# GpSimd instruction ordering, index columns for the MoE gather and scatter, and placement of the final-norm weight load

A Trainium2 kernel in raw Bass, reviewed for correctness before it was run.

## The reference

~~~python
import math
import jax, jax.numpy as jnp
from jax import lax
import numpy as np
D_MODEL = 1024
BATCH = 1
SEQ = 1024
DEPTH = 1
DEC_BATCH = 8
DEC_SEQ = 8
PAST_LEN = 8192
PAGE_SIZE = 128
D_MIX = D_MODEL
D_S5 = D_MIX // 2
D_LRU = D_MIX - D_S5
S5_GROUP = 16
S5_GROUPS = D_S5 // S5_GROUP
S5_STATE = 64
LRU_HEADS = 8
LRU_HEAD_DIM = D_LRU // LRU_HEADS
CONV_W = 4
LRU_C = 8.0
N_MEM = 256
XA_HEADS = 4
XA_HEAD_DIM = D_MODEL // XA_HEADS
N_EXPERT_GROUPS = 4
EXPERTS_PER_GROUP = 8
N_EXPERTS = N_EXPERT_GROUPS * EXPERTS_PER_GROUP
TOP_K_IN_GROUP = 2
D_FF_EXPERT = D_MODEL // 4
EPS = 1e-6
kernel_name = "hymba_s5_rglru_hiermoe_step"
def _rmsnorm(x, g):
    xf = x.astype(jnp.float32)
    y = xf * lax.rsqrt(jnp.mean(xf * xf, axis=-1, keepdims=True) + EPS)
    return (y * g.astype(jnp.float32)).astype(x.dtype)
def _complex_diag_combine(e1, e2):
    a1r, a1i, b1r, b1i = e1
    a2r, a2i, b2r, b2i = e2
    return (a2r * a1r - a2i * a1i,
            a2r * a1i + a2i * a1r,
            a2r * b1r - a2i * b1i + b2r,
            a2r * b1i + a2i * b1r + b2i)
def _real_diag_combine(e1, e2):
    a1, b1 = e1
    a2, b2 = e2
    return a2 * a1, a2 * b1 + b2
def _s5(u, h0_re, h0_im, lam_re, lam_im, log_dt, b_re, b_im, c_re, c_im, d_skip, w_glu, b_glu):
    f32 = jnp.float32
    bsz, s, _ = u.shape
    uf = u.astype(f32).reshape(bsz, s, S5_GROUPS, S5_GROUP)
    lr = lam_re.astype(f32)
    li = lam_im.astype(f32)
    dt = jnp.exp(log_dt.astype(f32))[:, None]
    mag = jnp.exp(lr * dt)
    ab_re = mag * jnp.cos(li * dt)
    ab_im = mag * jnp.sin(li * dt)
    den = lr * lr + li * li
    nr = ab_re - 1.0
    f_re = (nr * lr + ab_im * li) / den
    f_im = (ab_im * lr - nr * li) / den
    br = b_re.astype(f32)
    bi = b_im.astype(f32)
    bb_re = f_re[..., None] * br - f_im[..., None] * bi
    bb_im = f_re[..., None] * bi + f_im[..., None] * br
    bu_re = jnp.einsum("bsgc,gnc->bsgn", uf, bb_re)
    bu_im = jnp.einsum("bsgc,gnc->bsgn", uf, bb_im)
    h0r = h0_re.astype(f32)
    h0i = h0_im.astype(f32)
    bu_re = bu_re.at[:, 0].add(ab_re * h0r - ab_im * h0i)
    bu_im = bu_im.at[:, 0].add(ab_re * h0i + ab_im * h0r)
    a_re = jnp.broadcast_to(ab_re, bu_re.shape)
    a_im = jnp.broadcast_to(ab_im, bu_im.shape)
    _, _, h_re, h_im = lax.associative_scan(_complex_diag_combine, (a_re, a_im, bu_re, bu_im), axis=1)
    y = (jnp.einsum("bsgn,gcn->bsgc", h_re, c_re.astype(f32))
         - jnp.einsum("bsgn,gcn->bsgc", h_im, c_im.astype(f32))
         + d_skip.astype(f32) * uf)
    y = jax.nn.gelu(y.reshape(bsz, s, D_S5)).astype(u.dtype)
    out = y * jax.nn.sigmoid(y @ w_glu + b_glu)
    return out, h_re[:, -1], h_im[:, -1]
def _rglru(xb, gb, h0, conv_buf, conv_w, conv_b, w_a, b_a, w_x, b_x, lam):
    f32 = jnp.float32
    bsz, s, _ = xb.shape
    xp = jnp.concatenate([conv_buf.astype(xb.dtype), xb], axis=1)
    xc = conv_b + xp[:, 0:s] * conv_w[0]
    for k in range(1, CONV_W):
        xc = xc + xp[:, k:k + s] * conv_w[k]
    new_buf = xp[:, s:]
    xcf = xc.astype(f32)
    xh = xcf.reshape(bsz, s, LRU_HEADS, LRU_HEAD_DIM)
    r = jax.nn.sigmoid(jnp.einsum("bshi,hij->bshj", xh, w_a.astype(f32)) + b_a.astype(f32)).reshape(bsz, s, D_LRU)
    ig = jax.nn.sigmoid(jnp.einsum("bshi,hij->bshj", xh, w_x.astype(f32)) + b_x.astype(f32)).reshape(bsz, s, D_LRU)
    log_a = -LRU_C * r * jax.nn.softplus(-lam.astype(f32))
    a = jnp.exp(log_a)
    b = jnp.sqrt(-jnp.expm1(2.0 * log_a)) * (ig * xcf)
    b = b.at[:, 0].add(a[:, 0] * h0.astype(f32))
    _, h = lax.associative_scan(_real_diag_combine, (a, b), axis=1)
    y = (h * jax.nn.gelu(gb.astype(f32))).astype(xb.dtype)
    return y, h[:, -1], new_buf
def _mem_kv(mem, g_mem, w_k, w_v):
    bsz = mem.shape[0]
    m = _rmsnorm(mem, g_mem)
    k = (m @ w_k).reshape(bsz, N_MEM, XA_HEADS, XA_HEAD_DIM)
    v = (m @ w_v).reshape(bsz, N_MEM, XA_HEADS, XA_HEAD_DIM)
    return k, v
def _cross_attend(x, mem_k, mem_v, g, w_q, w_o):
    bsz, s, _ = x.shape
    h = _rmsnorm(x, g)
    q = (h @ w_q).reshape(bsz, s, XA_HEADS, XA_HEAD_DIM).astype(jnp.float32)
    sc = jnp.einsum("bshd,bmhd->bhsm", q, mem_k.astype(jnp.float32)) * (XA_HEAD_DIM ** -0.5)
    p = jax.nn.softmax(sc, axis=-1)
    o = jnp.einsum("bhsm,bmhd->bshd", p, mem_v.astype(jnp.float32)).reshape(bsz, s, D_MODEL)
    return o.astype(x.dtype) @ w_o
def _hier_moe(x, g, w_group, w_expert, w_gate, w_up, w_down):
    f32 = jnp.float32
    bsz, s, _ = x.shape
    hf = _rmsnorm(x, g).reshape(bsz * s, D_MODEL)
    lg = (hf @ w_group).astype(f32)
    pg = jax.nn.softmax(lg, axis=-1)
    _, gsel = lax.top_k(lg, 1)
    g_onehot = jax.nn.one_hot(gsel[:, 0], N_EXPERT_GROUPS, dtype=f32)
    pg_sel = jnp.sum(pg * g_onehot, axis=-1, keepdims=True)
    le = (hf @ w_expert).astype(f32).reshape(-1, N_EXPERT_GROUPS, EXPERTS_PER_GROUP)
    le_sel = jnp.einsum("tge,tg->te", le, g_onehot)
    top_v, top_i = lax.top_k(le_sel, TOP_K_IN_GROUP)
    gate_w = jax.nn.softmax(top_v, axis=-1) * pg_sel
    expert_id = gsel * EXPERTS_PER_GROUP + top_i
    combine = jnp.sum(jax.nn.one_hot(expert_id, N_EXPERTS, dtype=f32) * gate_w[..., None], axis=1)
    act = jax.nn.silu(jnp.einsum("td,edf->tef", hf, w_gate)) * jnp.einsum("td,edf->tef", hf, w_up)
    out = jnp.einsum("tef,efd->td", act * combine[..., None].astype(act.dtype), w_down)
    return out.reshape(bsz, s, D_MODEL).astype(x.dtype)
def _layer(x, mem_k, mem_v, s5_re, s5_im, lru_h, lru_conv, w):
    h = _rmsnorm(x, w["g_mix"])
    proj = h @ w["w_in"]
    u_s5 = proj[..., :D_S5]
    x_lru = proj[..., D_S5:D_S5 + D_LRU]
    g_lru = proj[..., D_S5 + D_LRU:]
    y_s5, s5_re_n, s5_im_n = _s5(u_s5, s5_re, s5_im, w["s5_lam_re"], w["s5_lam_im"], w["s5_log_dt"],
                                 w["s5_b_re"], w["s5_b_im"], w["s5_c_re"], w["s5_c_im"], w["s5_d"],
                                 w["s5_w_glu"], w["s5_b_glu"])
    y_lru, lru_h_n, lru_conv_n = _rglru(x_lru, g_lru, lru_h, lru_conv, w["lru_conv_w"], w["lru_conv_b"],
                                        w["lru_w_a"], w["lru_b_a"], w["lru_w_x"], w["lru_b_x"], w["lru_lam"])
    x = x + jnp.concatenate([y_s5, y_lru], axis=-1) @ w["w_out"]
    x = x + _cross_attend(x, mem_k, mem_v, w["g_xa"], w["xa_w_q"], w["xa_w_o"])
    x = x + _hier_moe(x, w["g_moe"], w["moe_w_group"], w["moe_w_expert"], w["moe_w_gate"], w["moe_w_up"], w["moe_w_down"])
    return x, s5_re_n, s5_im_n, lru_h_n, lru_conv_n
def setup_inputs(seed: int = 0) -> dict:
    key = jax.random.key(seed)
    ks = iter(jax.random.split(key, 64))
    f32 = jnp.float32
    L = DEPTH
    def nrm(shape, scale):
        return scale * jax.random.normal(next(ks), shape, f32)
    n_idx = jnp.arange(S5_STATE, dtype=f32)
    a_c = jax.random.uniform(next(ks), (L, D_LRU), f32, 0.9, 0.999)
    a_base = a_c ** (1.0 / LRU_C)
    return {
        "x_prompt": nrm((BATCH, SEQ, D_MODEL), 1.0),
        "x_sample": nrm((DEC_BATCH, DEC_SEQ, D_MODEL), 1.0),
        "mem_prompt": nrm((BATCH, N_MEM, D_MODEL), 1.0),
        "cache_mem_k": nrm((L, DEC_BATCH, N_MEM, XA_HEADS, XA_HEAD_DIM), 1.0),
        "cache_mem_v": nrm((L, DEC_BATCH, N_MEM, XA_HEADS, XA_HEAD_DIM), 1.0),
        "state_s5_re": nrm((L, DEC_BATCH, S5_GROUPS, S5_STATE), 0.3),
        "state_s5_im": nrm((L, DEC_BATCH, S5_GROUPS, S5_STATE), 0.3),
        "state_lru_h": nrm((L, DEC_BATCH, D_LRU), 0.5),
        "state_lru_conv": nrm((L, DEC_BATCH, CONV_W - 1, D_LRU), 1.0),
        "g_mix": 1.0 + nrm((L, D_MODEL), 0.02),
        "w_in": nrm((L, D_MODEL, D_S5 + 2 * D_LRU), D_MODEL ** -0.5),
        "s5_lam_re": -0.5 + nrm((L, S5_GROUPS, S5_STATE), 0.01),
        "s5_lam_im": math.pi * n_idx + nrm((L, S5_GROUPS, S5_STATE), 0.01),
        "s5_log_dt": jax.random.uniform(next(ks), (L, S5_GROUPS), f32, math.log(1e-3), math.log(1e-1)),
        "s5_b_re": nrm((L, S5_GROUPS, S5_STATE, S5_GROUP), (2 * S5_GROUP) ** -0.5),
        "s5_b_im": nrm((L, S5_GROUPS, S5_STATE, S5_GROUP), (2 * S5_GROUP) ** -0.5),
        "s5_c_re": nrm((L, S5_GROUPS, S5_GROUP, S5_STATE), (2 * S5_STATE) ** -0.5),
        "s5_c_im": nrm((L, S5_GROUPS, S5_GROUP, S5_STATE), (2 * S5_STATE) ** -0.5),
        "s5_d": nrm((L, S5_GROUPS, S5_GROUP), 1.0),
        "s5_w_glu": nrm((L, D_S5, D_S5), D_S5 ** -0.5),
        "s5_b_glu": nrm((L, D_S5), 0.02),
        "lru_conv_w": nrm((L, CONV_W, D_LRU), CONV_W ** -0.5),
        "lru_conv_b": nrm((L, D_LRU), 0.02),
        "lru_w_a": nrm((L, LRU_HEADS, LRU_HEAD_DIM, LRU_HEAD_DIM), LRU_HEAD_DIM ** -0.5),
        "lru_b_a": nrm((L, LRU_HEADS, LRU_HEAD_DIM), 0.02),
        "lru_w_x": nrm((L, LRU_HEADS, LRU_HEAD_DIM, LRU_HEAD_DIM), LRU_HEAD_DIM ** -0.5),
        "lru_b_x": nrm((L, LRU_HEADS, LRU_HEAD_DIM), 0.02),
        "lru_lam": jnp.log(a_base) - jnp.log1p(-a_base),
        "w_out": nrm((L, D_MIX, D_MODEL), D_MIX ** -0.5),
        "g_xa": 1.0 + nrm((L, D_MODEL), 0.02),
        "g_mem": 1.0 + nrm((L, D_MODEL), 0.02),
        "xa_w_q": nrm((L, D_MODEL, D_MODEL), D_MODEL ** -0.5),
        "xa_w_k": nrm((L, D_MODEL, D_MODEL), D_MODEL ** -0.5),
        "xa_w_v": nrm((L, D_MODEL, D_MODEL), D_MODEL ** -0.5),
        "xa_w_o": nrm((L, D_MODEL, D_MODEL), D_MODEL ** -0.5),
        "g_moe": 1.0 + nrm((L, D_MODEL), 0.02),
        "moe_w_group": nrm((L, D_MODEL, N_EXPERT_GROUPS), D_MODEL ** -0.5),
        "moe_w_expert": nrm((L, D_MODEL, N_EXPERTS), D_MODEL ** -0.5),
        "moe_w_gate": nrm((L, N_EXPERTS, D_MODEL, D_FF_EXPERT), D_MODEL ** -0.5),
        "moe_w_up": nrm((L, N_EXPERTS, D_MODEL, D_FF_EXPERT), D_MODEL ** -0.5),
        "moe_w_down": nrm((L, N_EXPERTS, D_FF_EXPERT, D_MODEL), D_FF_EXPERT ** -0.5),
        "g_final": 1.0 + nrm((D_MODEL,), 0.02),
    }
def reference(x_prompt, x_sample, mem_prompt, cache_mem_k, cache_mem_v, state_s5_re, state_s5_im,
              state_lru_h, state_lru_conv, g_mix, w_in, s5_lam_re, s5_lam_im, s5_log_dt, s5_b_re, s5_b_im,
              s5_c_re, s5_c_im, s5_d, s5_w_glu, s5_b_glu, lru_conv_w, lru_conv_b, lru_w_a, lru_b_a, lru_w_x,
              lru_b_x, lru_lam, w_out, g_xa, g_mem, xa_w_q, xa_w_k, xa_w_v, xa_w_o, g_moe, moe_w_group,
              moe_w_expert, moe_w_gate, moe_w_up, moe_w_down, g_final):
    f32 = jnp.float32
    xp = x_prompt
    xs = x_sample
    mk_p, mv_p = [], []
    s5r_p, s5i_p, lh_p, lc_p = [], [], [], []
    s5r_s, s5i_s, lh_s, lc_s = [], [], [], []
    for l in range(DEPTH):
        w = {
            "g_mix": g_mix[l], "w_in": w_in[l],
            "s5_lam_re": s5_lam_re[l], "s5_lam_im": s5_lam_im[l], "s5_log_dt": s5_log_dt[l],
            "s5_b_re": s5_b_re[l], "s5_b_im": s5_b_im[l], "s5_c_re": s5_c_re[l], "s5_c_im": s5_c_im[l],
            "s5_d": s5_d[l], "s5_w_glu": s5_w_glu[l], "s5_b_glu": s5_b_glu[l],
            "lru_conv_w": lru_conv_w[l], "lru_conv_b": lru_conv_b[l], "lru_w_a": lru_w_a[l],
            "lru_b_a": lru_b_a[l], "lru_w_x": lru_w_x[l], "lru_b_x": lru_b_x[l], "lru_lam": lru_lam[l],
            "w_out": w_out[l], "g_xa": g_xa[l], "xa_w_q": xa_w_q[l], "xa_w_o": xa_w_o[l],
            "g_moe": g_moe[l], "moe_w_group": moe_w_group[l], "moe_w_expert": moe_w_expert[l],
            "moe_w_gate": moe_w_gate[l], "moe_w_up": moe_w_up[l], "moe_w_down": moe_w_down[l],
        }
        mk, mv = _mem_kv(mem_prompt, g_mem[l], xa_w_k[l], xa_w_v[l])
        zr = jnp.zeros((BATCH, S5_GROUPS, S5_STATE), f32)
        zh = jnp.zeros((BATCH, D_LRU), f32)
        zc = jnp.zeros((BATCH, CONV_W - 1, D_LRU), xp.dtype)
        xp, a1, a2, a3, a4 = _layer(xp, mk, mv, zr, zr, zh, zc, w)
        mk_p.append(mk)
        mv_p.append(mv)
        s5r_p.append(a1)
        s5i_p.append(a2)
        lh_p.append(a3)
        lc_p.append(a4)
        xs, b1, b2, b3, b4 = _layer(xs, cache_mem_k[l], cache_mem_v[l], state_s5_re[l], state_s5_im[l],
                                    state_lru_h[l], state_lru_conv[l], w)
        s5r_s.append(b1)
        s5i_s.append(b2)
        lh_s.append(b3)
        lc_s.append(b4)
    y_prompt = _rmsnorm(xp, g_final)
    y_sample = _rmsnorm(xs, g_final)
    return (y_prompt, y_sample,
            jnp.stack(mk_p), jnp.stack(mv_p),
            jnp.stack(s5r_p), jnp.stack(s5i_p), jnp.stack(lh_p), jnp.stack(lc_p),
            jnp.stack(s5r_s), jnp.stack(s5i_s), jnp.stack(lh_s), jnp.stack(lc_s))
_drawn_inputs = setup_inputs
def setup_inputs(seed=0):
    import zlib
    import numpy as np
    out = dict(_drawn_inputs(seed))
    spreads = {}
    factors = {'s5_lam_re': 17.917,
     's5_b_glu': 7.094,
     'lru_b_a': 8.0,
     'lru_b_x': 8.0,
     'g_xa': 5.526,
     'g_mem': 2.76,
     'g_final': 8.353,
     'g_moe': 2.685}
    for name, (base, spread) in spreads.items():
        noise = np.random.default_rng([zlib.crc32(name.encode()), seed]).standard_normal(out[name].shape)
        drawn = base * np.exp(spread * noise) if base else spread * noise
        out[name] = __import__('jax').numpy.asarray(drawn.astype(out[name].dtype))
    for name, factor in factors.items():
        out[name] = (out[name] * factor).astype(out[name].dtype)
    return out
~~~

## The kernel before

This version failed with a data race:

~~~text
RaceCondition: Serialization hazard (Pool instruction with Q7 core 4 writing SBUF partitions 64-79 then Pool instruction with Q7 core 0 writing SBUF partitions 64-79): the earlier instruction is Pool instruction #20 and engine Pool is only synchronized with Pool instructions through #19 when the current instruction issues; two Q7 cores both reading, or both writing, the same 16 SBUF partitions at the same time can corrupt data and hang the Pool engine (seen on trn2 hardware). Make the Pool engine wait for the earlier instruction's completion before it issues the current one.
Earlier instruction:
I-406 :  PL TensorScalarAffineSelect wait:S[pool_own]>=8 out=[dt.float32@arena_set+21120:[[50960, 128], [1, 128]]] in=[R[Pool_zero], dt.float32@arena_set+21120:[[50960, 128], [1, 128]]] base=0 pattern=[[1, 128]] channel_multiplier=-1 compare_op=AluOpType.is_gt fill_value=nan  update:S[pool_own]++1
Current instruction:
I-407 :  PL Memset out=[dt.float32@arena_set+3282832:[[50960, 64], [1, 2]]] mode=Const constant=0  update:S[pool_own]++1
~~~

Parts that the change does not touch are left out, as marked.

~~~python
import math
from contextlib import ExitStack
import concourse.bass as bass
from concourse import mybir
D = 1024
P = 128
KD = D // P
SEQ = 1024
NB, DS = 8, 8
TOK = SEQ + NB * DS
NT = (TOK + P - 1) // P
ROWS = [min(P, TOK - i * P) for i in range(NT)]
CHUNKS = [(0, 512), (512, 512), (1024, TOK - 1024)]
DH = 512
CT = DH // P
GRP, GC, GN = 32, 16, 64
GP = GRP // 2
L = 8
CK = SEQ // L
CS = CK + NB
NM = 256
MT = NM // P
XH, XD = 4, 256
NG, NE, FF = 4, 32, 256
EPS = 1e-6
TWO_PI = 2.0 * math.pi
PI_HI, PI_MID = 6.28125, 1.9350051879882812e-03
PI_LO = TWO_PI - PI_HI - PI_MID
ROUND = 12582912.0
VECS = [("g_mix", 8), ("g_mem", 8), ("g_xa", 8), ("g_moe", 8), ("s5_b_glu", 4), ("s5_d", 4),
        ("lru_conv_w", 16), ("lru_conv_b", 4), ("lru_b_a", 4), ("lru_b_x", 4), ("lru_lam", 4),
        ("state_lru_h", 32)]
COL, _at = {}, 0
for _n, _k in VECS:
    COL[_n] = _at
    _at += _k
NVEC = _at
SEMS = """x_in0 x_in1 x_in2 par_in lam_in bnat_in state_in gate_w_in win_in0 win_in1
wkv_in0 wkv_in1 wkv_in2 glu_in u_out u_in y_out y_in klag_out t_in
tp_full tp_free ta_full ta_free ma_full ma_free md_full md_free
act_own dve_own pool_own ident_ok std_ok xn_ok
dt_ok ang_ok trig_ok scal_ok bbar_ok gnat_ok g_read h_ok klag_ok wab_zero t_zero small_ok
par_ok spx_ok xc_ok gates_ok te_ok sqrt_arg sq_ok ylru_ok xc_read s_ok end_ok hs_ok ydc_ok yg_ok
kv_grp in_grp t_read gates_mm s_mm lru_ends kv_out small_out chunk_out ys5_ok
wout_in wq_in wo_in x_res0 x_res1 x_res2 sq2_ok xn2_ok xn2_st0 xn2_st1 mx_ok exp_ok pn_ok cache_in0 cache_in1
q_st wr_in consts_ok lg_ok gexp_ok edif_ok eexp_ok a_ok r48_ok ro_ok ctl_ok idx_ok
ew_in0 ew_in1 ew_in2 ew_in3 xg_clear xg_in0 xg_in1 t_full t_free gu_full silu_ok prod_ok ht_full htm_ok d_full ya_ok yd_done y_st0 y_st1
x_go xw_in xg_in xt_full xt_free xgu_full xsilu_ok xprod_ok xht_full xhtm_ok xd_full xya_ok xyd_ok xy_st gcol_ok scol_ok
f_in0 f_in1 f_in2 gf_in f_sum f_std f_out f_st0 f_st1 f_st2 fin_x"""
def hybrid_layer(nc, I, O, W):
    f32, i32, u32 = mybir.dt.float32, mybir.dt.int32, mybir.dt.uint32
    ALU, ACT, AX = mybir.AluOpType, mybir.ActivationFunctionType, mybir.AxisListType
    MUL, ADD, SUB = ALU.mult, ALU.add, ALU.subtract
    ctx = ExitStack()
    with ctx:
        def sb(name, shape, dt=f32):
            return ctx.enter_context(nc.sbuf_tensor(name, shape, dt))
        sem = {n: ctx.enter_context(nc.semaphore(n)) for n in SEMS.split()}
        bank = [ctx.enter_context(nc.psum_tensor(f"bank{b}", [P, 512], f32)) for b in range(8)]
        ident = sb("ident", [P, P])
        par = sb("par", [P, 232])
        convst = par[:, 136:232].rearrange("p (s k c) -> p s k c", s=NB, k=3)
        rstd = sb("rstd", [P, 12])
        ssq = sb("ssq", [P, 12])
        m4sp, m8sp, spt = sb("m4sp", [P, 4]), sb("m8sp", [P, 4]), sb("spt", [P, 24])
        zero1 = sb("zero1", [P, 2])
        sp7 = sb("sp7", [P, 7, GP])
        pw = sb("pw", [P, 2, L + 1, GP])
        h0t = sb("h0t", [P, 2, NB, GP])
        fin = sb("fin", [P, 2, NB, GP])
        finp = sb("finp", [P, 2, GP])
        lh = sb("lh", [P, 1 + NB, CT])
        lc = sb("lc", [P, 1 + NB, 3, CT])
        rank_a = sb("arena", [P, 50960])
        def reg(at, *shape):
            n = 1
            for s in shape:
                n *= s
            ap = rank_a[:, at:at + n]
            if len(shape) == 1:
                return ap
            names = "abcdef"[:len(shape)]
            return ap.rearrange(f"p ({' '.join(names)}) -> p {' '.join(names)}", **dict(zip(names, shape)))
        R_KT, R_V, R_HT, R_UT, R_GL, R_XL = 0, 2048, 4096, 12800, 17152, 21504
        R_H, R_G, R_WR, R_TMP = 25964, 30572, 34668, 42860
# ... lines 86 to 88 left out
        XLW = 3 + SEQ + NB * (3 + DS)
# ... lines 90 to 104 left out
        GH = 8
# ... lines 106 to 127 left out
        TP, TA, MA, MD = (0, 1), (6, 7), (2, 3), (4, 5)
# ... lines 129 to 131 left out
        TSPLIT = [(0, 3), (3, 6), (6, 8)]
        junk = reg(R_UT, D)
        ptmp2 = sb('ptmp2', [P, 96])
        st_flat = reg(R_HT + 4096, 2 * GP * CS)
        rot = [rot1, rot2]
        def tile_fills(n):
            return 1 + 2 * (n + 1) + (4 if n >= 5 else 0)
        HT_READY = [tile_fills(5), tile_fills(9), tile_fills(10)]
        G_TP0 = tile_fills(10) + 4
        MA_Q = 8 + 36 + 24 + 16 + 12 + 24
        MA_PV = MA_Q
        MA_R = MA_PV + 16 + NB + NT
        TP_XA = G_TP0 + 8 + 2
        TP_P = TP_XA + 2 * NT
        TP_S = TP_P + 16
        TP_M = TP_S + 5 * NB
        Y_TA0 = 8
        R_E2 = R_XL + NT * D
        xres = reg(R_XL, NT, D)
        wout = reg(R_HT, KD, D)
        h2 = reg(50960 - KD * TOK, KD, TOK)
        wq = reg(R_E2, KD, D)
        wo = reg(R_UT, KD, D)
        qq = ht
        xns = [reg(R_E2 + 8192 + D * s, D) for s in range(2)]
        junk2, junk3 = reg(R_E2 + 8192 + 2320, D), reg(R_E2 + 6144, D)
        cache = [reg(R_E2 + 4096 * s, 2, MT, D) for s in range(2)]
        prob = [reg(R_E2 + 8192 + 1024 * s, 4, NM) for s in range(2)]
        ptr = reg(R_E2 + 8192 + 2048, MT, 512)
        ktb = reg(R_E2 + 8192, KD, NM)
        probs = [reg(R_E2 + 8192 + 2048 + NM * s, NM) for s in range(2)]
        pts = reg(R_E2 + 8192 + 2560, MT, P)
        smx, srs = sb("smx", [P, 16]), sb("srs", [P, 16])
        wr = sb("wr", [P, KD, NG + NE])
        wcomb = sb("wcomb", [P, NT, 2])
        idxg, idxs = sb("idxg", [P, 48], u32), sb("idxs", [P, 48], u32)
        gcol, scol = sb("gcol", [P, 2], u32), sb("scol", [P, 2], u32)
        ctl = sb("ctl", [1, 20], i32)
        ones, tri, iota = (reg(R_UT + KD * D + P * j, P) for j in range(3))
        val = reg(R_UT + KD * D + 3 * P, NT, 2)
        lg = reg(R_E2 + 8192 + 2048, NT, NG + NE)
        R_M = 50960 - KD * TOK
        xgt = [reg(R_M + 1024 * s, KD, P) for s in range(2)]
        hsil = [reg(R_M + 2048 + FF * s, FF) for s in range(2)]
        hpr = [reg(R_M + 2560 + FF * s, FF) for s in range(2)]
        htr = [reg(R_M + 3072 + FF * s, 2, P) for s in range(2)]
        yst = [reg(R_M + 3584 + D * s, D) for s in range(2)]
        R_R = R_M + 5632
        le, oh = reg(R_R, NT, NE), reg(R_R + 288, NT, 2, NE)
        r48 = reg(R_R, NT, 2, 48)
        aa, ac, otmp = reg(R_R + 864, NT, NE), reg(R_R + 1152, NT, NE), reg(R_R + 1440, NT, 2, NE)
        m8, i8f, g8 = reg(R_R + 2016, NT, 8), reg(R_R + 2088, NT, 8), reg(R_R + 2160, NT, 8)
        i8 = i8f.bitcast(u32)
        sm = reg(R_R + 2232, 16, 2 * NT)
        cnt = reg(R_R + 2520, 4, NE)
        ovf = reg(R_R + 2648, 20)
        ovt = reg(R_E2 + 8192, 16, NE)
        ro = [reg(R_E2 + 8192 + 256 * s, 2, P) for s in range(8)]
        ew = [reg(a, 6144) for a in (0, 6144, R_E2, R_UT)]
        xg = [reg(R_E2 + 6144 + D * s, D) for s in range(2)]
        fy = [reg(2048 * s, 2, D) for s in range(3)]
        fo = [reg(6144 + D * s, D) for s in range(3)]
        gfin, junkf = reg(9216, D), reg(10240, D)
        SLOTS = NE + 16
# ... lines 196 to 198 left out
        def _(sp):
# ... lines 200 to 281 left out
            def load_expert(e, buf, s="ew_in"):
                gu = buf[:, 0:4096].rearrange("p (k n) -> p k n", k=KD)
                dn = buf[:, 4096:6144].rearrange("p (k n) -> p k n", k=2)
                for src, dst in ((I["w_gate"], gu[:, :, 0:FF]), (I["w_up"], gu[:, :, FF:]), (I["w_down"], dn)):
                    if isinstance(e, int):
                        v = src[e].rearrange("(k p) n -> p k n", p=P)
                    else:
                        v = src[bass.ds(e, 1)].rearrange("e (k p) n -> p (e k) n", p=P)
                    sp.dma_start(dst, v).then_inc(s, 16)
            sp.wait_ge(sem["ma_full"], MA_PV + 16 + NB)
            sp.wait_ge(sem["ma_free"], MA_PV + 16 + NB)
            for e in range(3):
                load_expert(e, ew[e], sem[f"ew_in{e}"])
            for i in range(NT):
                sp.wait_ge(sem["xn2_ok"], NT + i + 1)
                sp.dma_start(W["xn"][i * P:i * P + ROWS[i], :], xns[i % 2][0:ROWS[i], :]).then_inc(sem[f"xn2_st{i % 2}"], 16)
            sp.wait_ge(sem["md_full"], 4 * NT)
            load_expert(3, ew[3], sem["ew_in3"])
            with sp.Fori(1, NE // 4) as i:
                for b in range(4):
                    sp.wait_ge(sem["d_full"], i * 4 + (b - 3))
                    load_expert(i * 4 + b, ew[b], sem[f"ew_in{b}"])
            sp.wait_ge(sem["ctl_ok"], 1)
            with sp.If(sp.value_load(ctl[0:1, 16:17], min_val=0, max_val=16) > 0):
                with sp.Fori(0, 16) as i:
                    sp.wait_ge(sem["x_go"], i + 1)
                    ev = sp.value_load(ctl[0:1, bass.ds(i, 1)], min_val=0, max_val=NE - 1)
                    load_expert(ev, ew[0], sem["xw_in"])
            sp.dma_start(gfin[:, :], I["g_final"].to_broadcast([P, D])).then_inc(sem["gf_in"], 16)
            sp.wait_ge(sem["fin_x"], 1)
            for i in range(NT + 2):
                if i < NT:
                    r = ROWS[i]
                    if i >= 3:
                        sp.wait_ge(sem["f_sum"], i - 2)
                    for c in range(2):
                        sp.dma_start(fy[i % 3][0:r, c, :], W["moe"][c * TOK + i * P:c * TOK + i * P + r, :]).then_inc(sem[f"f_in{i % 3}"], 16)
                if i >= 2:
                    o = i - 2
                    sp.wait_ge(sem["f_out"], o + 1)
                    dst = O["y_p"][o * P:o * P + P, :] if o < 8 else O["y_s"]
                    sp.dma_start(dst, fo[o % 3][0:ROWS[o], :]).then_inc(sem[f"f_st{o % 3}"], 16)
            for o in range(3):
                sp.wait_ge(sem[f"f_st{o}"], 48)
            sp.wait_ge(sem["kv_out"], 32)
        @block.gpsimd
        def _(pool):
            nc.gpsimd.memset(ident[:, :], 0.0).then_inc(sem["pool_own"], 1)
            pool.wait_ge(sem["pool_own"], 1)
            nc.gpsimd.affine_select(out=ident[:, :], in_=ident[:, :], compare_op=ALU.not_equal, fill=1.0, base=0,
                                    pattern=[[-1, P]], channel_multiplier=1).then_inc(sem["pool_own"], 1)
            nc.gpsimd.memset(zero1[:, 0:1], 0.0).then_inc(sem["pool_own"], 1)
            nc.gpsimd.memset(zero1[:, 1:2], EPS).then_inc(sem["pool_own"], 1)
            pool.wait_ge(sem["pool_own"], 4)
            nc.gpsimd.memset(par[:, 104:136], 0.0).then_inc(sem["ident_ok"], 1)
            pool.wait_ge(sem["par_ok"], 1)
            for ri in range(2):
                pool.dma_start(stin[ri], I["state_s5"][ri]).then_inc(sem["state_in"], 16)
            pool.wait_ge(sem["klag_ok"], 8)
            pool.dma_start(W["klag"].rearrange("c (g n) -> c g n", g=GRP), klag[0:16, :, :, :].rearrange("c a b n -> c (a b) n")).then_inc(sem["klag_out"], 16)
            pool.wait_ge(sem["ma_full"], 44)
            nc.gpsimd.memset(wab[:, :, :, :], 0.0).then_inc(sem["wab_zero"], 1)
            pool.wait_ge(sem["ma_full"], 84)
            nc.gpsimd.memset(tmat[:, :, :], 0.0).then_inc(sem["t_zero"], 1)
            pool.wait_ge(sem["md_full"], 2 * NT)
            nc.gpsimd.memset(ones[:, :], 1.0).then_inc(sem["pool_own"], 1)
            nc.gpsimd.memset(tri[:, :], 1.0).then_inc(sem["pool_own"], 1)
            nc.gpsimd.iota(iota[:, :], pattern=[[1, P]], base=0, channel_multiplier=0, allow_small_or_imprecise_dtypes=True).then_inc(sem["pool_own"], 1)
            nc.gpsimd.iota(val[:, :, :], pattern=[[P, NT], [TOK, 2]], base=1, channel_multiplier=1, allow_small_or_imprecise_dtypes=True).then_inc(sem["pool_own"], 1)
            pool.wait_ge(sem["pool_own"], 8)
            nc.gpsimd.affine_select(out=tri[:, :], in_=tri[:, :], compare_op=ALU.is_gt, fill=0.0, base=0, pattern=[[1, P]],
                                    channel_multiplier=-1).then_inc(sem["pool_own"], 1)
            nc.gpsimd.memset(val[ROWS[8]:P, NT - 1, :], 0.0).then_inc(sem["pool_own"], 1)
            pool.wait_ge(sem["pool_own"], 10)
            pool.wait_ge(sem["ma_full"], MA_PV + 16 + NB)
            nc.gpsimd.memset(lg[:, :, :], 0.0).then_inc(sem["consts_ok"], 1)
            pool.wait_ge(sem["sq2_ok"], 2 * NT)
            for b in range(2):
                nc.gpsimd.memset(xg[b][:, :], 0.0).then_inc(sem["xg_clear"], 1)
            pool.wait_ge(sem["xg_clear"], 2)
            pool.wait_ge(sem["idx_ok"], 1)
            pool.wait_ge(sem["xn2_st0"], 80)
            pool.wait_ge(sem["xn2_st1"], 64)
            def fetch(slot, b, n, done):
                nc.gpsimd.tensor_copy(gcol[:, b % 2:b % 2 + 1], idxg[:, bass.ds(slot, 1)]).then_inc(sem["gcol_ok"], 1)
                pool.wait_ge(sem["gcol_ok"], n)
                nc.gpsimd.indirect_dma_start(out=xg[b % 2][:, :], out_offset=None, in_=W["xn"],
                                             in_offset=bass.IndirectOffsetOnAxis(ap=gcol[:, b % 2:b % 2 + 1], axis=0),
                                             bounds_check=TOK - 1, oob_is_err=False).then_inc(sem[done], 16)
            def store(slot, b, n, done):
                nc.gpsimd.tensor_copy(scol[:, b % 2:b % 2 + 1], idxs[:, bass.ds(slot, 1)]).then_inc(sem["scol_ok"], 1)
                pool.wait_ge(sem["scol_ok"], n)
                nc.gpsimd.indirect_dma_start(out=W["moe"], out_offset=bass.IndirectOffsetOnAxis(ap=scol[:, b % 2:b % 2 + 1], axis=0),
                                             in_=yst[b % 2][:, :], in_offset=None,
                                             bounds_check=2 * TOK - 1, oob_is_err=False).then_inc(sem[done], 16)
            def expert(e, b, r, more):
                first = isinstance(e, int)
                if more:
                    pool.wait_ge(sem["t_full"], e * 2 + 2)
                    pool.wait_ge(sem[f"xg_in{b % 2}"], (r * 2 + (b // 2 + 1)) * 16)
                    fetch(e + 2, b, e + 3, f"xg_in{b % 2}")
                pool.wait_ge(sem["ya_ok"], e + 1)
                pool.wait_ge(sem["yd_done"], e + 1)
                if not (first and e < 2):
                    pool.wait_ge(sem[f"y_st{b % 2}"], (r * 2 + b // 2) * 16)
                store(e, b, e + 1, f"y_st{b % 2}")
            fetch(0, 0, 1, "xg_in0")
            fetch(1, 1, 2, "xg_in1")
            for b in range(4):
                expert(b, b, 0, True)
            with pool.Fori(1, NE // 4 - 1) as r:
                for b in range(4):
                    expert(r * 4 + b, b, r, True)
            for b in range(4):
                expert(NE - 4 + b, b, NE // 4 - 1, b < 2)
            for b in range(2):
                pool.wait_ge(sem[f"y_st{b}"], 16 * NE // 2)
            pool.wait_ge(sem["ctl_ok"], 1)
            with pool.If(pool.value_load(ctl[0:1, 16:17], min_val=0, max_val=16) > 0):
                nc.gpsimd.memset(gcol[:, 0:1].bitcast(f32), 0.0).then_inc(sem["x_go"], 1)
                with pool.Fori(0, 16) as i:
                    fetch(i + NE, 0, i + (NE + 1), "xg_in")
                    pool.wait_ge(sem["xya_ok"], i + 1)
                    pool.wait_ge(sem["xyd_ok"], i + 1)
                    store(i + NE, 0, i + (NE + 1), "xy_st")
                    pool.wait_ge(sem["xy_st"], (i + 1) * 16)
                    nc.gpsimd.tensor_copy(scol[:, 1:2], scol[:, 0:1]).then_inc(sem["x_go"], 1)
            nc.gpsimd.memset(gcol[:, 1:2].bitcast(f32), 0.0).then_inc(sem["fin_x"], 1)
        @block.tensor
        def _(pe):
            tp, ta, ma, md = Count(), Count(), Count(), Count()
            def claim(ring, count, free):
                n = count.next()
                if n >= 2:
                    pe.wait_ge(sem[free], n - 1)
                return bank[ring[n % 2]]
            pe.wait_ge(sem["ident_ok"], 1)
            pe.wait_ge(sem["par_in"], 16 * (len(VECS) + 1))
            b = claim(TP, tp, "tp_free")
            nc.tensor.transpose(b[:, 0:NVEC], parin[0:NVEC, :], ident[0:NVEC, 0:NVEC])
            nc.tensor.transpose(b[:, 136:232], cstin[0:96, :], ident[0:96, 0:96]).then_inc(sem["tp_full"], 1)
            def norm_t(n):
                r = P if n < MT else ROWS[n - MT]
                pe.wait_ge(sem["xn_ok"], n + 1)
                for hf in range(2):
                    b = claim(TP, tp, "tp_free")
                    for k in range(4):
                        c = (hf * 4 + k) * P
                        last = nc.tensor.transpose(b[:, k * P:k * P + r], xst[n % 3][0:r, c:c + P], ident[0:r, 0:r])
                    last.then_inc(sem["tp_full"], 1)
            def memory(q):
                pe.wait_ge(sem[f"wkv_in{q % 3}"], 16 * (q // 3 + 1))
                for m in range(MT):
                    b = claim(MA, ma, "ma_free")
                    for k in range(KD):
# ... lines 437 to 455 left out
            for n in range(8, NT + MT):
                norm_t(n)
            def project(g, slot, fills):
                pe.wait_ge(sem[f"win_in{slot}"], fills * 16)
                for ci, (c0, w) in enumerate(CHUNKS):
                    if g == 0:
                        pe.wait_ge(sem["tp_free"], HT_READY[ci])
                    for m in range(CT):
                        b = claim(MA, ma, "ma_free")
                        for k in range(KD):
                            last = nc.tensor.matmul(b[:, 0:w], win[slot][:, k, m * P:m * P + P], ht[:, k, c0:c0 + w], start=k == 0, stop=k == KD - 1)
                        last.then_inc(sem["ma_full"], 1)
            project(0, 0, 1)
# ... lines 469 to 505 left out
            for c in range(CT):
                pe.wait_ge(sem["xc_ok"], c + 1)
                for a in range(2):
                    for c0, w in CHUNKS:
                        b = claim(MA, ma, "ma_free")
                        nc.tensor.matmul(b[:, 0:w], wab[:, a, c, :], xc[:, c, c0:c0 + w], start=True, stop=True).then_inc(sem["ma_full"], 1)
            pe.wait_ge(sem["u_in"], 16 * L)
            for gp in range(GP):
                b = claim(MA, ma, "ma_free")
                for ri in range(2):
                    for l in range(2):
                        last = nc.tensor.matmul(b[64 * l:64 * l + 64, ri * CS:ri * CS + CS], gmat[:, gp, ri, 64 * l:64 * l + 64],
                                                uch[:, 2 * gp + l, :], start=True, stop=True)
                last.then_inc(sem["ma_full"], 1)
            pe.wait_ge(sem["lru_ends"], 1)
# ... lines 521 to 532 left out
            for gp in range(GP):
                for l in range(2):
                    b = claim(TA, ta, "ta_free")
                    g, o = 2 * gp + l, 0
                    nc.tensor.matmul(b[:, o:o + CS], tmat[:, g, :], uch[:, g, :], start=True, stop=False)
                    for ri in range(2):
                        last = nc.tensor.matmul(b[:, o + 1:o + CS], hmat[64 * l:64 * l + 64, ri, gp, 1:L + 1, :].rearrange("p t c -> p (t c)"),
# ... lines 540 to 550 left out
            def resid(i, lhs, w):
                if i == 0:
                    pe.wait_ge(sem[w[1]], 16)
                for nh in range(2):
# ... lines 555 to 557 left out
                    last.then_inc(sem["md_full"], 1)
            def norm2_t(i, done):
                pe.wait_ge(sem["xn2_ok"], done + i + 1)
                r = ROWS[i]
                for hf in range(2):
# ... lines 563 to 669 left out
            for i in range(NT):
                last = nc.tensor.matmul(b[:, i * NE:i * NE + NE], tri[:, :], aa[:, i, :], start=True, stop=i == 0)
                if i:
                    last = nc.tensor.matmul(b[:, i * NE:i * NE + NE], ones[:, :], ac[:, i - 1, :], start=False, stop=True)
            nc.tensor.matmul(b[:, NT * NE:NT * NE + NE], ones[:, :], ac[:, NT - 1, :], start=True, stop=True).then_inc(sem["md_full"], 1)
            pe.wait_ge(sem["r48_ok"], 1)
            b = claim(MD, md, "md_free")
            for i in range(NT):
                pe.wait_ge(sem["ro_ok"], i + 1)
                for c in range(2):
                    last = nc.tensor.matmul(b[:, 0:SLOTS], ro[i % 8][:, c, :], r48[:, i, c, :], start=i == 0 and c == 0, stop=i == NT - 1 and c == 1)
                last.then_inc(sem["md_full"], 1)
            def ew_gu(b):
                return ew[b][:, 0:4096].rearrange("p (k n) -> p k n", k=KD)
            def rows_t(e, b, ready, need, full, free):
                pe.wait_ge(sem[ready], need)
                for hf in range(2):
                    if free is not None:
                        pe.wait_ge(sem["t_free"], free + hf)
                    for k in range(4):
# ... lines 690 to 700 left out
            def down(b, full):
# ... lines 702 to 705 left out
                last.then_inc(sem[full], 1)
            def expert(e, b, r, ahead):
                if ahead > 1:
                    rows_t(e + 2, b, f"xg_in{b % 2}", (r * 2 + (b // 2 + 2)) * 16, "t_full", e * 2 + 3)
                pe.wait_ge(sem["prod_ok"], e + 1)
                prod_t(b, "ht_full")
# ... lines 712 to 716 left out
                pe.wait_ge(sem["htm_ok"], e + 1)
                if not (isinstance(e, int) and e == 0):
                    pe.wait_ge(sem["ya_ok"], e)
                    pe.wait_ge(sem["yd_done"], e)
                down(b, "d_full")
            pe.wait_ge(sem["md_free"], 38)
            rows_t(0, 0, "xg_in0", 16, "t_full", None)
            rows_t(1, 1, "xg_in1", 16, "t_full", 1)
            pe.wait_ge(sem["ew_in0"], 48)
            pe.wait_ge(sem["t_free"], 2)
            gate_up(0, "gu_full")
            for b in range(4):
                expert(b, b, 0, 2)
            with pe.Fori(1, NE // 4 - 1) as r:
                for b in range(4):
                    expert(r * 4 + b, b, r, 2)
            for b in range(4):
                expert(NE - 4 + b, b, NE // 4 - 1, min(2, 3 - b))
            pe.wait_ge(sem["ctl_ok"], 1)
            with pe.If(pe.value_load(ctl[0:1, 16:17], min_val=0, max_val=16) > 0):
                with pe.Fori(0, 16) as i:
                    rows_t(0, 0, "xg_in", (i + 1) * 16, "xt_full", None)
                    pe.wait_ge(sem["xw_in"], (i + 1) * 48)
                    pe.wait_ge(sem["xt_free"], i * 2 + 2)
                    gate_up(0, "xgu_full")
                    pe.wait_ge(sem["xprod_ok"], i + 1)
                    prod_t(0, "xht_full")
                    pe.wait_ge(sem["xhtm_ok"], i + 1)
                    down(0, "xd_full")
        @block.scalar
        def _(act):
# ... lines 748 to 758 left out
            def drain(ring, count, full, out, w, func, free, **kw):
                n = count.next()
                act.wait_ge(sem[full], n + 1)
                nc.scalar.activation(out, bank[ring[n % 2]][0:out.shape[0], 0:w] if isinstance(w, int) else w(bank[ring[n % 2]]), func, **kw).then_inc(sem[free], 1)
            for n in range(5):
                square(n)
# ... lines 765 to 830 left out
            for j, (t0, t1) in enumerate(TSPLIT):
                for m in range(CT):
# ... lines 833 to 835 left out
                    drain(MA, ma, "ma_full", sig[i % 2][:, 0:(t1 - t0) * CS], (t1 - t0) * CS, ACT.Sigmoid, "ma_free",
                          bias=par[:, COL["s5_b_glu"] + m:COL["s5_b_glu"] + m + 1])
            def square2(i, done, junk_):
                r = ROWS[i]
                act.wait_ge(sem["md_free"], 2 * done + 2 * i + 2)
                link(nc.scalar.activation(junk_[0:r, :], xres[0:r, i, :], ACT.Square, accum_out=ssq[0:r, i:i + 1]))
                nc.scalar.activation(rstd[0:r, i:i + 1], ssq[0:r, i:i + 1], ACT.Sqrt, scale=1.0 / D, bias=zero1[0:r, 1:2]).then_inc(sem["sq2_ok"], 1)
# ... lines 843 to 847 left out
            def exps(s):
                for j in range(2):
                    act.wait_ge(sem["mx_ok"], 2 * s + j + 1)
                    if s >= 2 and j == 0:
                        act.wait_ge(sem["tp_full"], TP_P + 2 * (s - 1))
                    n = ta.next()
# ... lines 854 to 883 left out
            nc.scalar.activation(cm(1)[:, 0:NT], cm(0)[:, 0:NT], ACT.Exp).then_inc(sem["eexp_ok"], 1)
            def silu(b, done):
                nc.scalar.activation(hsil[b % 2][:, :], bank[2 + b % 2][:, 0:FF], ACT.Silu).then_inc(sem[done], 1)
            def prod_copy(b, done):
                nc.scalar.activation(htr[b % 2][:, :, :].rearrange("p k t -> p (k t)"), bank[6 + b % 2][:, 0:FF], ACT.Copy).then_inc(sem[done], 1)
            def y_first(b, done):
                nc.scalar.activation(yst[b % 2][:, 0:512], bank[4][:, :], ACT.Copy).then_inc(sem[done], 1)
            def expert(e, b, r, more):
                first = isinstance(e, int)
                act.wait_ge(sem["ht_full"], e + 1)
                if not (first and e < 2):
                    act.wait_ge(sem["d_full"], e - 1)
                prod_copy(b, "htm_ok")
                if more:
                    act.wait_ge(sem["gu_full"], e + 2)
                    if not (first and e < 1):
                        act.wait_ge(sem["prod_ok"], e)
                    silu(b + 1, "silu_ok")
                act.wait_ge(sem["d_full"], e + 1)
                if not (first and e < 2):
                    act.wait_ge(sem[f"y_st{b % 2}"], (r * 2 + b // 2) * 16)
                y_first(b, "ya_ok")
            act.wait_ge(sem["gu_full"], 1)
            silu(0, "silu_ok")
            for b in range(4):
                expert(b, b, 0, True)
            with act.Fori(1, NE // 4 - 1) as r:
                for b in range(4):
                    expert(r * 4 + b, b, r, True)
            for b in range(4):
                expert(NE - 4 + b, b, NE // 4 - 1, b < 3)
            act.wait_ge(sem["ctl_ok"], 1)
            with act.If(act.value_load(ctl[0:1, 16:17], min_val=0, max_val=16) > 0):
                with act.Fori(0, 16) as i:
                    act.wait_ge(sem["xgu_full"], i + 1)
                    silu(0, "xsilu_ok")
                    act.wait_ge(sem["xht_full"], i + 1)
                    prod_copy(0, "xhtm_ok")
                    act.wait_ge(sem["xd_full"], i + 1)
                    y_first(0, "xya_ok")
            for i in range(NT):
                r = ROWS[i]
# ... lines 926 to 929 left out
        def _(dve):
            own = Count()
            tp, md = Count(), Count()
            V = nc.vector
# ... lines 934 to 1020 left out
            link(V.tensor_copy(q[15], q[10]), V.tensor_copy(q[16], q[9]), V.tensor_copy(q[17], q[6]))
            for _ in range(int(math.log2(L))):
                link(V.tensor_tensor(q[18], q[15], q[15], MUL), V.tensor_tensor(q[19], q[16], q[16], MUL), V.tensor_tensor(q[17], q[17], q[17], MUL))
                link(V.scalar_tensor_tensor(q[16], q[15], 2.0, q[16], MUL, MUL))
# ... lines 1025 to 1168 left out
            for j, (t0, t1) in enumerate(TSPLIT):
                for m in range(CT):
# ... lines 1171 to 1173 left out
                    V.tensor_tensor(ut[:, m, :].rearrange("p (k t) -> p t k", t=L)[:, t0:t1, :],
                                    yd[:, m, t0 * CS:t1 * CS].rearrange("p (t k) -> p t k", k=CS),
                                    sig[i % 2][:, 0:w].rearrange("p (t k) -> p t k", k=CS), MUL).then_inc(sem["ys5_ok"], 1)
            def resid(i, done):
                r = ROWS[i]
                if done == 0:
                    dve.wait_ge(sem[f"x_res{i // 4}"], 16)
                for nh in range(2):
# ... lines 1182 to 1184 left out
                    V.tensor_tensor(xs_, xs_, bank[MD[n % 2]][0:r, :], ADD).then_inc(sem["md_free"], 1)
                dve.wait_ge(sem["sq2_ok"], done + i + 1)
                link(V.reciprocal(rstd[0:r, i:i + 1], rstd[0:r, i:i + 1]))
                if i >= 2:
                    dve.wait_ge(sem["tp_full"], (TP_M if done else TP_XA) + 2 * (i - 1))
                    if done:
                        dve.wait_ge(sem[f"xn2_st{i % 2}"], 16 * (i // 2))
                V.tensor_scalar(xns[i % 2][0:r, :], xres[0:r, i, :], rstd[0:r, i:i + 1], None, MUL).then_inc(sem["xn2_ok"], 1)
# ... lines 1193 to 1251 left out
            NEG = -3.0e38
# ... lines 1253 to 1324 left out
            link(V.tensor_tensor(w_, v_, w_, ADD))
            link(V.tensor_copy(idxs[:, :], v_))
            V.tensor_copy(idxg[:, :], w_).then_inc(sem["idx_ok"], 1)
            dve.wait_ge(sem["ro_ok"], NT)
            dve.wait_ge(sem["md_full"], 37 + NT)
# ... lines 1330 to 1332 left out
            V.tensor_copy(ctl[0:1, 0:17], ovf[0:1, 0:17]).then_inc(sem["ctl_ok"], 1)
            def rows(b, done):
                for hf in range(2):
                    dve.wait_ge(*done(hf))
                    V.tensor_tensor(xgt[b % 2][:, 4 * hf:4 * hf + 4, :], bank[hf][:, :].rearrange("p (k t) -> p k t", k=4),
                                    par[:, COL["g_moe"] + 4 * hf:COL["g_moe"] + 4 * hf + 4].unsqueeze(2).to_broadcast([P, 4, P]), MUL).then_inc(*done(2 + hf))
            def product(b, done):
                V.tensor_tensor(hpr[b % 2][:, :], hsil[b % 2][:, :], bank[2 + b % 2][:, FF:2 * FF], MUL).then_inc(sem[done], 1)
            def y_second(b, done):
                V.tensor_copy(yst[b % 2][:, 512:1024], bank[5][:, :]).then_inc(sem[done], 1)
            def main_rows(e, b):
                rows(b, lambda j: (sem["t_full"], e * 2 + (j + 1)) if j < 2 else (sem["t_free"], 1))
            def expert(e, b, r, ahead):
                first = isinstance(e, int)
                if ahead > 1:
                    dve.wait_ge(sem["gu_full"], e + 1)
                    main_rows(e + 2, b)
                if ahead > 0:
                    dve.wait_ge(sem["silu_ok"], e + 2)
                    if not (first and e < 1):
                        dve.wait_ge(sem["ht_full"], e)
                    product(b + 1, "prod_ok")
                dve.wait_ge(sem["d_full"], e + 1)
                if not (first and e < 2):
                    dve.wait_ge(sem[f"y_st{b % 2}"], (r * 2 + b // 2) * 16)
                y_second(b, "yd_done")
            main_rows(0, 0)
# ... lines 1360 to 1362 left out
            for b in range(4):
                expert(b, b, 0, 2)
            with dve.Fori(1, NE // 4 - 1) as r:
                for b in range(4):
                    expert(r * 4 + b, b, r, 2)
            for b in range(4):
                expert(NE - 4 + b, b, NE // 4 - 1, min(2, 3 - b))
            with dve.If(dve.value_load(ctl[0:1, 16:17], min_val=0, max_val=16) > 0):
                with dve.Fori(0, 16) as i:
                    rows(0, lambda j: (sem["xt_full"], i * 2 + (j + 1)) if j < 2 else (sem["xt_free"], 1))
                    dve.wait_ge(sem["xsilu_ok"], i + 1)
                    product(0, "xprod_ok")
                    dve.wait_ge(sem["xd_full"], i + 1)
                    y_second(0, "xyd_ok")
            def fsum(i):
                r = ROWS[i]
# ... lines 1379 to 1394 left out
_INS = {"x": (TOK, D), "mem": (NM, D), "wk": (D, D), "wv": (D, D), "w_in": (D, 3 * DH), "w_glu": (DH, DH)}
def kernel(**inputs):
    import numpy as _np
    import concourse.bacc as _bacc
    from concourse import mybir as _mybir
    from concourse.bass_utils import run_bass_kernel_spmd as _run
# ... lines 1401 to 1404 left out
    def dram_in(name, array):
        array = _np.ascontiguousarray(array)
        arrays["in_" + name] = array
        return nc.dram_tensor("in_" + name, array.shape, f32, kind="ExternalInput").ap()
    I = {"x": dram_in("x", _np.concatenate([a["x_prompt"].reshape(SEQ, D), a["x_sample"].reshape(NB * DS, D)])),
# ... lines 1410 to 1434 left out
    O = {n: nc.dram_tensor("out_" + n, flat[n], f32, kind="ExternalOutput").ap() for n, _ in shapes}
    O["s5_p"], O["s5_s"] = [O["s5_re_p"], O["s5_im_p"]], [O["s5_re_s"], O["s5_im_s"]]
    W = {n: nc.dram_tensor("work_" + n, s, f32, kind="Internal").ap()
# ... lines 1438 to 1442 left out
~~~

## The change

The change makes the Pool engine wait between the `tri` select and the partial-partition `val` memset, so that no two Q7 cores serve the same partitions at once. The expert loop on Pool is unrolled in Python, and each indirect DMA takes its index column straight from `idxg` or `idxs`. This drops the staging copies, `scol` and two semaphores. The `g_final` load now waits until expert buffer 1 has had its last load and its last use, because it lands inside that buffer.

~~~diff
--- before.py
+++ after.py
@@ -44,9 +44,9 @@
 kv_grp in_grp t_read gates_mm s_mm lru_ends kv_out small_out chunk_out ys5_ok
 wout_in wq_in wo_in x_res0 x_res1 x_res2 sq2_ok xn2_ok xn2_st0 xn2_st1 mx_ok exp_ok pn_ok cache_in0 cache_in1
 q_st wr_in consts_ok lg_ok gexp_ok edif_ok eexp_ok a_ok r48_ok ro_ok ctl_ok idx_ok
 ew_in0 ew_in1 ew_in2 ew_in3 xg_clear xg_in0 xg_in1 t_full t_free gu_full silu_ok prod_ok ht_full htm_ok d_full ya_ok yd_done y_st0 y_st1
-x_go xw_in xg_in xt_full xt_free xgu_full xsilu_ok xprod_ok xht_full xhtm_ok xd_full xya_ok xyd_ok xy_st gcol_ok scol_ok
+x_go xw_in xg_in xt_full xt_free xgu_full xsilu_ok xprod_ok xht_full xhtm_ok xd_full xya_ok xyd_ok xy_st
 f_in0 f_in1 f_in2 gf_in f_sum f_std f_out f_st0 f_st1 f_st2 fin_x"""
 def hybrid_layer(nc, I, O, W):
     f32, i32, u32 = mybir.dt.float32, mybir.dt.int32, mybir.dt.uint32
     ALU, ACT, AX = mybir.AluOpType, mybir.ActivationFunctionType, mybir.AxisListType
@@ -164,9 +164,9 @@
         smx, srs = sb("smx", [P, 16]), sb("srs", [P, 16])
         wr = sb("wr", [P, KD, NG + NE])
         wcomb = sb("wcomb", [P, NT, 2])
         idxg, idxs = sb("idxg", [P, 48], u32), sb("idxs", [P, 48], u32)
-        gcol, scol = sb("gcol", [P, 2], u32), sb("scol", [P, 2], u32)
+        gcol = sb("gcol", [P, 2], u32)
         ctl = sb("ctl", [1, 20], i32)
         ones, tri, iota = (reg(R_UT + KD * D + P * j, P) for j in range(3))
         val = reg(R_UT + KD * D + 3 * P, NT, 2)
         lg = reg(R_E2 + 8192 + 2048, NT, NG + NE)
@@ -306,8 +306,10 @@
                 with sp.Fori(0, 16) as i:
                     sp.wait_ge(sem["x_go"], i + 1)
                     ev = sp.value_load(ctl[0:1, bass.ds(i, 1)], min_val=0, max_val=NE - 1)
                     load_expert(ev, ew[0], sem["xw_in"])
+            sp.wait_ge(sem["d_full"], NE - 2)
+            sp.wait_ge(sem["ew_in1"], 48 * NE // 4)
             sp.dma_start(gfin[:, :], I["g_final"].to_broadcast([P, D])).then_inc(sem["gf_in"], 16)
             sp.wait_ge(sem["fin_x"], 1)
             for i in range(NT + 2):
                 if i < NT:
@@ -350,8 +352,9 @@
             nc.gpsimd.iota(val[:, :, :], pattern=[[P, NT], [TOK, 2]], base=1, channel_multiplier=1, allow_small_or_imprecise_dtypes=True).then_inc(sem["pool_own"], 1)
             pool.wait_ge(sem["pool_own"], 8)
             nc.gpsimd.affine_select(out=tri[:, :], in_=tri[:, :], compare_op=ALU.is_gt, fill=0.0, base=0, pattern=[[1, P]],
                                     channel_multiplier=-1).then_inc(sem["pool_own"], 1)
+            pool.wait_ge(sem["pool_own"], 9)
             nc.gpsimd.memset(val[ROWS[8]:P, NT - 1, :], 0.0).then_inc(sem["pool_own"], 1)
             pool.wait_ge(sem["pool_own"], 10)
             pool.wait_ge(sem["ma_full"], MA_PV + 16 + NB)
             nc.gpsimd.memset(lg[:, :, :], 0.0).then_inc(sem["consts_ok"], 1)
@@ -361,53 +364,41 @@
             pool.wait_ge(sem["xg_clear"], 2)
             pool.wait_ge(sem["idx_ok"], 1)
             pool.wait_ge(sem["xn2_st0"], 80)
             pool.wait_ge(sem["xn2_st1"], 64)
-            def fetch(slot, b, n, done):
-                nc.gpsimd.tensor_copy(gcol[:, b % 2:b % 2 + 1], idxg[:, bass.ds(slot, 1)]).then_inc(sem["gcol_ok"], 1)
-                pool.wait_ge(sem["gcol_ok"], n)
+            def fetch(slot, b, done):
                 nc.gpsimd.indirect_dma_start(out=xg[b % 2][:, :], out_offset=None, in_=W["xn"],
-                                             in_offset=bass.IndirectOffsetOnAxis(ap=gcol[:, b % 2:b % 2 + 1], axis=0),
+                                             in_offset=bass.IndirectOffsetOnAxis(ap=idxg[:, slot:slot + 1], axis=0),
                                              bounds_check=TOK - 1, oob_is_err=False).then_inc(sem[done], 16)
-            def store(slot, b, n, done):
-                nc.gpsimd.tensor_copy(scol[:, b % 2:b % 2 + 1], idxs[:, bass.ds(slot, 1)]).then_inc(sem["scol_ok"], 1)
-                pool.wait_ge(sem["scol_ok"], n)
-                nc.gpsimd.indirect_dma_start(out=W["moe"], out_offset=bass.IndirectOffsetOnAxis(ap=scol[:, b % 2:b % 2 + 1], axis=0),
+            def store(slot, b, done):
+                nc.gpsimd.indirect_dma_start(out=W["moe"], out_offset=bass.IndirectOffsetOnAxis(ap=idxs[:, slot:slot + 1], axis=0),
                                              in_=yst[b % 2][:, :], in_offset=None,
                                              bounds_check=2 * TOK - 1, oob_is_err=False).then_inc(sem[done], 16)
-            def expert(e, b, r, more):
-                first = isinstance(e, int)
-                if more:
+            fetch(0, 0, "xg_in0")
+            fetch(1, 1, "xg_in1")
+            for e in range(NE):
+                if e + 2 < NE:
                     pool.wait_ge(sem["t_full"], e * 2 + 2)
-                    pool.wait_ge(sem[f"xg_in{b % 2}"], (r * 2 + (b // 2 + 1)) * 16)
-                    fetch(e + 2, b, e + 3, f"xg_in{b % 2}")
+                    pool.wait_ge(sem[f"xg_in{e % 2}"], (e // 2 + 1) * 16)
+                    fetch(e + 2, e, f"xg_in{e % 2}")
                 pool.wait_ge(sem["ya_ok"], e + 1)
                 pool.wait_ge(sem["yd_done"], e + 1)
-                if not (first and e < 2):
-                    pool.wait_ge(sem[f"y_st{b % 2}"], (r * 2 + b // 2) * 16)
-                store(e, b, e + 1, f"y_st{b % 2}")
-            fetch(0, 0, 1, "xg_in0")
-            fetch(1, 1, 2, "xg_in1")
-            for b in range(4):
-                expert(b, b, 0, True)
-            with pool.Fori(1, NE // 4 - 1) as r:
-                for b in range(4):
-                    expert(r * 4 + b, b, r, True)
-            for b in range(4):
-                expert(NE - 4 + b, b, NE // 4 - 1, b < 2)
+                if e >= 2:
+                    pool.wait_ge(sem[f"y_st{e % 2}"], (e // 2) * 16)
+                store(e, e, f"y_st{e % 2}")
             for b in range(2):
                 pool.wait_ge(sem[f"y_st{b}"], 16 * NE // 2)
             pool.wait_ge(sem["ctl_ok"], 1)
             with pool.If(pool.value_load(ctl[0:1, 16:17], min_val=0, max_val=16) > 0):
-                nc.gpsimd.memset(gcol[:, 0:1].bitcast(f32), 0.0).then_inc(sem["x_go"], 1)
-                with pool.Fori(0, 16) as i:
-                    fetch(i + NE, 0, i + (NE + 1), "xg_in")
-                    pool.wait_ge(sem["xya_ok"], i + 1)
-                    pool.wait_ge(sem["xyd_ok"], i + 1)
-                    store(i + NE, 0, i + (NE + 1), "xy_st")
-                    pool.wait_ge(sem["xy_st"], (i + 1) * 16)
-                    nc.gpsimd.tensor_copy(scol[:, 1:2], scol[:, 0:1]).then_inc(sem["x_go"], 1)
-            nc.gpsimd.memset(gcol[:, 1:2].bitcast(f32), 0.0).then_inc(sem["fin_x"], 1)
+                for x in range(16):
+                    nc.gpsimd.tensor_copy(gcol[:, 0:1], idxg[:, 0:1]).then_inc(sem["x_go"], 1)
+                    pool.wait_ge(sem["x_go"], x + 1)
+                    fetch(NE + x, 0, "xg_in")
+                    pool.wait_ge(sem["xya_ok"], x + 1)
+                    pool.wait_ge(sem["xyd_ok"], x + 1)
+                    store(NE + x, 0, "xy_st")
+                    pool.wait_ge(sem["xy_st"], (x + 1) * 16)
+            nc.gpsimd.tensor_copy(gcol[:, 1:2], idxg[:, 0:1]).then_inc(sem["fin_x"], 1)
         @block.tensor
         def _(pe):
             tp, ta, ma, md = Count(), Count(), Count(), Count()
             def claim(ring, count, free):
~~~

## The check

The check is the build for the chip, then a run in the instruction-level simulator with its race detector on. The run must end, and the outputs must be finite and agree with the reference within bounds. The ways it can end:

A. it passes
B. a data race: two accesses to the same memory (SBUF, PSUM or DRAM) that nothing orders, a PSUM bank conflict among them
C. a semaphore race: a wait that different increments can meet, or an increment or clear that is not ordered with a wait and can change what the wait sees
D. deadlock or hang: instructions wait on each other for ever, whether the build finds the cycle, the simulator stops, or the run times out
E. NaN or inf turns up in an output or on the way
F. wrong values: finite, but they differ from the reference by more than the check allows
G. a read of memory that was never written or still holds another tile's data, or an access out of bounds
H. the build refuses the kernel: no space, an operand or instruction that the hardware rules do not allow, or a check of the builder such as low-precision accumulation
I. the chip stops the program with an error

## The review, before the run

**Reported hazard.** The `pool_own` increments are ident memset 1, select 2, `zero1` 3 and 4, ones/tri/two iotas 5 to 8, `tri` select 9, `val` memset 10. The new `pool.wait_ge(sem["pool_own"], 9)` covers exactly the select named in the report. The memset on `val[ROWS[8]:P]` is the only Pool compute instruction that starts off partition 0. The existing wait for 10 separates it from the `lg` memset, which uses the ordinary core mapping again.

**Other Pool pairs.**
- The `xg` memsets are closed by `xg_clear` 2 before the first gather.
- The main expert loop now holds only indirect DMAs, so no copy over all eight cores can overlap index reading.
- In the overflow loop each `tensor_copy` into `gcol` is waited through `x_go` x+1 before the fetch. `xy_st` (x+1)*16 is waited before the next copy.
- The first overflow copy and the `fin_x` copy follow both `y_st` waits at 256. Fetches 30 and 31 are covered transitively through `ya_ok` 32.

**Index sources.** `idxs` is written under `link`, then `idxg` with `idx_ok`. Pool waits for `idx_ok` before any fetch. Both tensors have 48 columns and the largest slot is NE+15 = 47. Nothing shown rewrites them. Static `[128, 1]` slices have the shape the old `gcol` slices had.

**Gather reuse.** `rows_t` raises `t_full` by two per expert, so `e * 2 + 2` means PE has read `xg[e%2]`. `xg_in{e%2}` at (e//2+1)*16 means fetch e has landed. PE asks for (r*2+b//2+2)*16, which is fetch e+2. The old dynamic expressions reduce to the same numbers.

**Scatter reuse.** Store e waits `ya_ok` and `yd_done` e+1 and the earlier store of its parity at (e//2)*16. ACT and DVE use the same `y_st` bound before refilling `yst`. One DMA per `y_st` semaphore is in flight, so partial increments cannot mix.

**Overflow handshake.** `x_go` used to reach 17 and now reaches 16. SP waits i+1 for i up to 15, and increment x+1 follows scatter x-1. Reuse of `ew[0]`, `xg[0]` and `yst[0]` stays ordered.

**`gfin`.** It occupies 9216 to 10240, inside `ew[1]` at 6144 to 12288. The last expert on that buffer is 29, and `d_full` ≥ 30 means its down matmul has ended, with its gate and up matmuls before it. `ew_in1` reaches 8 loads × 3 DMAs × 16 = 384 = `48 * NE // 4`. Overflow loads use only `ew[0]`. From SP these waits need only loads already issued, so they add no cycle.

**Final region.** `fy` lies over `ew[0]`, but SP waits `fin_x`, which follows every scatter. `fo` and `junkf` lie over `ew[1]` and are used by DVE and ACT after `d_full` 32.

**PSUM.** Banks 0/1 are guarded by `t_free`, 2/3 by `prod_ok`, 4/5 by `ya_ok` and `yd_done`, and 6/7 by `htm_ok`. None of this changed.

**Removed names.** `scol`, `gcol_ok` and `scol_ok` have no remaining use in the visible text. Arithmetic, dtypes and routing are untouched.

**Least trust.** Stores e and e+1 may be in flight together on `W["moe"]`. They touch disjoint rows if slots hold unique (token, choice) targets, and the Trainium skill's DMA page requires unique scatter indices only within one DMA. A detector that treats a scatter as covering the whole tensor would object. The earlier run also stopped before the cross-attention scores and MoE, so hidden lines there, such as `ro` reusing the `xns` space, carry residual risk of a race.

Chances: A 67%, B 16%, C 3%, D 2%, E 1%, F 5%, G 2%, H 3%, I 1%.

Forecast: A

## The result

The version passed the check.

## Why

**The reported pair.** The earlier run named the select on `tri` (I-406) and the memset of 64 partitions and two elements (I-407). The second is `val[ROWS[8]:P, NT - 1, :]`, since `ROWS[8]` is 1088 - 1024 = 64. It starts at partition 64, and the report has core 0 serving partitions 64-79 there, while core 4 served them in the full-height select.

`pool_own` stands at 2 after the `ident` pair, 4 after `zero1`, 8 after `ones`, `tri` and the two iotas, and 9 after the select. `pool.wait_ge(sem["pool_own"], 9)` before the memset therefore waits for that select. The report said Pool was synchronized "only … through #19", and the wait adds the missing one. A wait for 8 there, or the wait placed after the memset, would have left the pair open. The existing wait for 10 then separates the memset from the `lg` memset.

**Index columns.** DVE writes `idxs`, then `idxg` with `idx_ok`, and Pool waits for `idx_ok` before the first fetch. Both tensors have 48 columns and the highest slot is `NE + 15` = 47. No staging column is left to be overwritten under a running gather.

**Gather buffers.** Fetch e+2 goes into `xg[e % 2]`. `t_full` at `e * 2 + 2` says PE has transposed expert e out of it. `xg_in` at `(e // 2 + 1) * 16` says fetch e has fully landed, so one semaphore never counts two gathers at once. With e = 4r + b, `e // 2` equals `r * 2 + b // 2`, so PE's unchanged waits still match.

**Scatter buffers.** Store e waits for `ya_ok` and `yd_done` at e + 1 and for the previous store of its parity at `(e // 2) * 16`. Sixteen stores per parity give 256, which is `16 * NE // 2`.

**`gfin`.** It covers 9216 to 10240, inside `ew[1]` (6144 to 12288). In the old order, SP's last wait in the load loop was i = 7, b = 3, which is `d_full` ≥ 28. That did not cover expert 29, the last user of `ew[1]`. The new wait for `NE - 2` = 30 does; 29 would have fallen one expert short. `ew_in1` receives one load before the loop and seven in it, and 8 × 48 = 384 = `48 * NE // 4`. A threshold above 384 would have hung SP.

**Overflow.** Each trip raises `x_go` once, 16 in all, and SP waits for at most 16. Trip x raises it only after `xy_st` reached x * 16. By then PE, ACT and DVE have finished with `ew[0]`, `xg[0]` and `yst[0]`.

**Not settled.** The earlier run stopped at the Pool pair, so it does not show whether the old staging copies or the unguarded `gfin` load would have been reported. No run with only one of the three edits is shown (not run). Whether the data made `ctl[0:1, 16:17]` positive is not shown either; if it did not, the overflow branch is argued from the code alone. The bodies of `gate_up`, of `link` and of the final sum are left out in whole or in part, so the pass vouches for them, not the text.

## On a chip

The Trainium skill's page "DMA: Bandwidth & Descriptors" says that an indirect scatter must not repeat a destination index within one DMA, because on trn2 one writer's data is kept, so the result on a chip depends on the in-bounds indices of `idxs` being unique inside each slot; the code that builds those indices is partly left out. Whether two scatters in flight on `W["moe"]` always name different rows also rests on those indices. No run on a chip is shown.

## The review in hindsight

The forecast was right. The step that decided it was counting `pool_own` to 9 and finding that the new wait "covers exactly the select named in the report". The `gfin` arithmetic (`d_full` ≥ 30, 8 × 3 × 16 = 384) then closed the `g_final` edit.

Two things were thinner. The review showed that the new `gfin` waits suffice, but not what SP had guaranteed before, which was only `d_full` ≥ 28 when the overflow branch was not taken. That number shows why the added lines matter. It also checked the overflow handshake without saying that the branch depends on the data, so a pass may not exercise it.

The doubt about `ro` over `xns` was fair. Both start at `R_E2 + 8192` and span 2048 columns. DVE's visible wait `16 * (i // 2)` does not reach the last store of either parity, Pool's waits for 80 and 64 come only after `idx_ok`, and any other wait lies in lines left out. The pass showed no race there. The worry about overlapping scatters on `W["moe"]` was also left open in the text, and the detector did not object.

## What to carry to other kernels

Consecutive Pool instructions do not wait for each other's Q7 cores, as the Trainium skill's page "GPSIMD Engine Reference" says. When one of them starts at a partition other than 0, compare which core serves which partitions in the Pool instructions around it that may still be running, and count the semaphore up to the exact instruction before it. When a load is placed inside a buffer that an earlier phase still cycles through, find the last use of that buffer by number and check that both its last read and its last load are awaited.
